# A change to a kernel

A Trainium2 kernel in raw Bass. Each change is traced through the code before it is run; then its result is given, and at the end why.

## The inputs

From the reference program:

~~~python
D_MODEL = 1024
BATCH = 1
SEQ = 512
DEPTH = 1
GRID_W = 64
CTX_LEN = 256
GLA_HEADS = 4
GLA_DK = 64
GLA_DV = 128
GLA_KEY = GLA_HEADS * GLA_DK
GLA_VAL = GLA_HEADS * GLA_DV
GLA_RANK = 16
GLA_CHUNK = 64
GATE_NORMALIZER = 16.0
POOL_WINDOWS = (2, 4, 8, 16)
POOL_GROUPS = 4
POOL_CH = 128
POOL_WIDTH = POOL_GROUPS * POOL_CH
N_BRANCHES = 2
N_EXPERTS = 16
D_EXPERT = 1024
EC_CAPACITY = 2
EPS = 1e-6
CTX_COLS = (GLA_KEY, GLA_VAL, GLA_RANK, GLA_RANK)
N_CTX_COLS = GLA_KEY + GLA_VAL + 2 * GLA_RANK
ALL_COLS = (N_CTX_COLS, GLA_KEY, GLA_VAL, POOL_WIDTH, N_BRANCHES * D_MODEL)
D_IN = N_CTX_COLS + GLA_KEY + GLA_VAL + POOL_WIDTH + N_BRANCHES * D_MODEL
DEPTH_2 = 2
HEAD_DIM = 64
ROPE_THETA = 10000.0
NORM_EPS = 1e-6
QUERY_BLOCK = 128
N_MEM = 256
SWA_HEADS = 8
SWA_KV_HEADS = 2
SWA_WINDOW = 128
NSA_HEADS = 8
NSA_KV_GROUPS = 2
NSA_CMP_BLOCK = 32
NSA_CMP_STRIDE = 16
NSA_SEL_BLOCK = 64
NSA_N_SEL = 16
NSA_WINDOW = 512
NSA_FORCE_BONUS = 1e4
MLA_HEADS = 8
N_BRANCH = 3
def setup_inputs(seed=0):
    out = dict(first_inputs(seed))
    for name, value in second_inputs(seed + 1).items():
        if name != "x":
            out[name + "_2"] = value
    return out
def setup_inputs(seed=0):
    import zlib
    import numpy as np
    out = dict(_drawn_inputs(seed))
    spreads = {}
    factors = {'ctx': 2.72,
     'c_ctx': 3.761,
     'norm1_g': 6.382,
     'norm2_g': 7.023,
     'b_decay': 6.935,
     'gla_norm_g': 8.0,
     'swa_sinks_2': 5.187,
     'nsa_pe_k_2': 8.0,
     'nsa_pe_v_2': 2.712,
     'mla_q_norm_2': 4.65,
     'mla_kv_norm_2': 2.802,
     'norm_xattn_2': 3.425}
    for name, (base, spread) in spreads.items():
        noise = np.random.default_rng([zlib.crc32(name.encode()), seed]).standard_normal(out[name].shape)
        drawn = base * np.exp(spread * noise) if base else spread * noise
        out[name] = jnp.asarray(drawn.astype(out[name].dtype))
    for name, factor in factors.items():
        out[name] = (out[name] * factor).astype(out[name].dtype)
    return out
~~~

## The kernel

This version passes the check below. Parts that the changes do not touch are left out, as marked.

~~~python
from contextlib import ExitStack
import concourse.bass as bass
from concourse import mybir
import numpy as np
F32 = mybir.dt.float32
I32 = mybir.dt.int32
U32 = mybir.dt.uint32
ALU = mybir.AluOpType
ACT = mybir.ActivationFunctionType
AX = mybir.AxisListType
P = 128
T, D, CTX, MEM = 512, 1024, 256, 256
KD, TT = D // P, T // P
DKH, DV, CHUNK = 64, 128, 64
WINDOWS = (2, 4, 8, 16)
ROWS, COLS = T // 64, 64
E, CAP, FE = 16, 2 * T // 16, 1024
LAYERS = 2
HEADS, HD = 8, 64
NCMP = (T - 32) // 16 + 1
FF = 2816
NFF = FF // P
MLA_D, MLA_R, MLA_C = 96, 384, 256
EPS = 1e-6
MASKED = -1e30
SLOT = 16
RING = 4
TILES_ONE = 384 + (4 + 2 + 1 + 2 + 4) * 8 + 32 + 8 * 2 * 12 + 64
TILES_EXPERT = 3 * 64
TILES_LAYER = ((5 + 2 + 6 + 1 + 5) * 8 + 32 + 64 + 24 + 16 + 8 + 3 * 8 * 12 + 64 + 4 * 32
               + NFF * 16 + NFF * 8)
def slots_of(tiles):
    return -(-tiles // (SLOT * RING)) * RING
SLOTS_ONE, SLOTS_EXPERT, SLOTS_LAYER = slots_of(TILES_ONE), TILES_EXPERT // SLOT, slots_of(TILES_LAYER)
SLOTS = SLOTS_ONE + E * SLOTS_EXPERT + LAYERS * SLOTS_LAYER
def numbered(stages):
    first, n = {}, 0
    for name, count in stages:
        first[name] = n
        n += count
    return first, n
ONE, N_ONE = numbered([
# ... lines 43 to 46 left out
LAY, N_LAY = numbered([
# ... lines 48 to 53 left out
BANKS = 3
BANK0 = 5
LAST_DOWN = max(t for t in range(8) if (LAY["down"] + t) % BANKS == 0)
def rope_order(n):
    order = [("raw", 0)]
    for j in range(n):
        if j + 1 < n:
            order.append(("raw", j + 1))
        order.append(("perm", j))
    return order
def columns(parts):
    at, n = {}, 0
    for name, width in parts:
        at[name] = (n, width)
        n += width
    return at, n
CST, N_CST = columns([("ident", P), ("ones", P), ("causal", P), ("recent", P), ("perm", P), ("permM", P),
# ... lines 71 to 73 left out
CSE, N_CSE = columns([("iota", CAP), ("cidx", 1), ("pairsel", 8 * P)])
# ... lines 75 to 81 left out
    def put(arr, at, name, v):
        o, w = at[name]
        arr[:, o:o + w] = v
# ... lines 85 to 125 left out
def two_blocks(nc, stream, xT_d, ctxT_d, memT_d, pos_d, cst_d, cs1_d, cse_d, inv_d, pr1_d, pr2_d, out_d):
    ctx = ExitStack()
    with ctx:
        def sb(name, shape, dt=F32):
            return ctx.enter_context(nc.sbuf_tensor(name, shape, dt))
        def sem(name):
            return ctx.enter_context(nc.semaphore(name))
        x = sb("x", [P, KD, T])
        h = sb("h", [P, KD, T])
        ring = sb("ring", [P, RING, SLOT * P])
        cst = sb("cst", [P, N_CST])
        gfinal = sb("gfinal", [P, KD])
        sq = sb("sq", [P, 2, T])
# ... lines 139 to 142 left out
        bank = ctx.enter_context(nc.psum_tensor("bank", [P, 8, 512], F32))
        ARENA = 28096
        arena = sb("arena", [P, ARENA])
        where = [0]
        def carve(n, dims=None, **sizes):
            a = arena[:, where[0]:where[0] + n]
            where[0] += n
            assert where[0] <= ARENA, where[0]
            return a.rearrange(dims, **sizes) if dims else a
# ... lines 152 to 156 left out
        c2 = carve(KD * 32, "p (k c) -> p k c", k=KD)
# ... lines 158 to 176 left out
        SS = poolreg.rearrange("p (d c e) -> p d c e", d=4, c=12)
# ... lines 178 to 188 left out
        xs_all = carve(8 * D, "p (e k c) -> p e k c", e=8, k=KD)
        yexp = xs_all.rearrange("p e k c -> p e (k c)")
# ... lines 191 to 204 left out
        pr2 = carve(N_PR2)
        Q = carve(4096, "p (m t) -> p m t", m=8)
        K = carve(4096, "p (m t) -> p m t", m=8)
        V = carve(2048)
# ... lines 209 to 211 left out
        OT = carve(2048, "p (m t) -> p m t", m=4)
# ... lines 213 to 218 left out
        cmpb = carve(32 * NCMP, "p (j c) -> p j c", j=32)
# ... lines 220 to 229 left out
        def c_(name):
            o, w = CST[name]
            return cst[:, o:o + w]
        def p1(name, i=None):
            o, w = PR1[name]
            return pr1[:, o:o + w] if i is None else pr1[:, o + i:o + i + 1]
        def p2(name, i=None):
            o, w = PR2[name]
            return pr2[:, o:o + w] if i is None else pr2[:, o + i:o + i + 1]
        def ce_(name):
            o, w = CSE[name]
            return cse[:, o:o + w]
        landed = [sem(f"landed{i}") for i in range(RING)]
        slot_read = sem("slot_read")
# ... lines 244 to 249 left out
        loaded_pr2 = sem("loaded_pr2")
# ... lines 251 to 254 left out
        squared, summed = sem("squared"), sem("summed")
# ... lines 256 to 293 left out
            def __init__(self, first, made_sem, taken_sem, base):
                self.first, self.made_sem, self.taken_sem, self.base = first, made_sem, taken_sem, base
            def no(self, name, t=0):
                return self.first[name] + t
            def bank(self, n):
                return bank[:, BANK0 + n % BANKS, :]
            def wait_made(self, eng, n):
                eng.wait_ge(self.made_sem, self.base + n + 1)
            def wait_taken(self, eng, n):
                eng.wait_ge(self.taken_sem, self.base + n + 1)
# ... lines 304 to 347 left out
        UNITS = units()
        N_UNITS = len(UNITS)
        SECTION = [[u for u in UNITS if u["sec"] == s] for s in range(4)]
        N_CMPU = sum(u["kind"] == "cmp" for u in UNITS)
        cmp_no = {u["n"]: i for i, u in enumerate(u for u in UNITS if u["kind"] == "cmp")}
        block = ctx.enter_context(nc.Block())
        @block.sync
        def _(sp):
            def load(j, s):
                sp.dma_start(ring[:, s, :], stream[bass.ds(j * RING + s, 1)].rearrange("a p n -> p (a n)")
                             ).then_inc(landed[s], 16)
            for s in range(RING):
                sp.dma_start(ring[:, s, :], stream[s]).then_inc(landed[s], 16)
            with sp.Fori(1, SLOTS // RING) as j:
                for s in range(RING):
                    sp.wait_ge(slot_read, j * RING + (s - RING + 1))
                    load(j, s)
        @block.tensor
        def _(pe):
            class Weights:
                def __init__(self, slots_before):
                    self.rot0, self.pos, self.seen, self.back = slots_before, 0, 0, 0
                    self.held = False
                def tile(self, n=1):
                    s = self.pos // SLOT
                    assert (self.pos + n - 1) // SLOT == s
                    if s == self.seen:
                        pe.wait_ge(landed[s % RING], self.rot0 * 16 + 16 * (s // RING + 1))
                        self.seen += 1
                    a = ring[:, s % RING, (self.pos % SLOT) * P:(self.pos % SLOT + n) * P]
                    self.pos += n
                    return a
                def pending(self):
                    if self.held:
                        return 0
                    done = self.pos // SLOT - self.back
                    self.back += done
                    return done
                def finish(self, tiles, slots):
                    assert self.pos == tiles, (self.pos, tiles)
                    while self.seen < slots:
                        pe.wait_ge(landed[self.seen % RING], self.rot0 * 16 + 16 * (self.seen // RING + 1))
                        pe.matmul(bank[0:2, 4, 0:2], ring[:, self.seen % RING, 0:2], ring[:, self.seen % RING, 0:2],
                                  start=True, stop=True)
                        self.seen += 1
                    n = slots - self.back
                    if n:
                        pe.drain().then_inc(slot_read, n)
            W = [None]
            N = [None]
            def mm(out, lhsT, rhs, start, stop, loose=False, hold=False):
                ins = pe.matmul(out, lhsT, rhs, start=start, stop=stop, skip_group_check=loose)
                return ins
            def release():
                n = W[0].pending()
                if n:
                    pe.drain().then_inc(slot_read, n)
            def begin(n):
                if n >= BANKS:
                    N[0].wait_taken(pe, n - BANKS)
                return N[0].bank(n)
            def gemm(n, rhs, nk, width=T, m=P, normed=None):
                b = begin(n)
                for k in range(nk):
                    if normed is not None:
                        pe.wait_ge(h_made, normed + k + 1)
                    ins = mm(b[0:m, 0:width], W[0].tile(), rhs(k), k == 0, k == nk - 1)
                ins.then_inc(N[0].made_sem, 1)
                release()
            def gemm_tok(n0, lhs, count, nk, width):
                quads = [W[0].tile(4) for _ in range(nk)]
                for m in range(count):
                    b = begin(n0 + m)
                    for k in range(nk):
                        ins = mm(b[:, 0:width], lhs(k, m), quads[k][:, 0:width], k == 0, k == nk - 1)
                    ins.then_inc(N[0].made_sem, 1)
                release()
            def rms_sum(n, sq0, nk, width=T):
                b = begin(n)
                for k in range(nk):
                    pe.wait_ge(squared, sq0 + k + 1)
                    ins = mm(b[:, 0:width], c_("ones"), sq[:, k % 2, 0:width], k == 0, k == nk - 1)
                    ins.then_inc(summed, 1)
                pe.drain().then_inc(N[0].made_sem, 1)
            W[0] = Weights(0)
            N[0] = Numbers(ONE, made1, taken1, 0)
            n1 = N[0].no
            pe.wait_ge(c2_ready, 1)
            def ada_step(b, k):
                for j in range(4):
                    ins = mm(b[32 * j:32 * j + 32, :], c2[:, k, :], W[0].tile(4), k == 0, k == KD - 1, loose=True)
                return ins
            ada_bank = begin(n1("ada"))
            for k in range(4):
                ada_step(ada_bank, k)
                release()
            rms_sum(n1("rms_x"), 0, KD)
            rms_sum(n1("rms_c"), KD, KD, CTX)
            for k in range(4, KD):
                ins = ada_step(ada_bank, k)
                if k < KD - 1:
                    release()
            ins.then_inc(made1, 1)
            release()
            N[0].wait_taken(pe, n1("ada"))
            b = begin(n1("adaT"))
            for q in range(4):
# ... lines 455 to 459 left out
                gemm(n1("pool", g), xh, KD, normed=0 if g == 0 else None)
            pe.wait_ge(h_made, 2 * KD)
            def gemm2(n):
                ws = [W[0].tile() for _ in range(KD)]
                for i, (src, w) in enumerate(((xh, T), (ch, CTX))):
                    b = begin(n + i)
                    for k in range(KD):
                        ins = mm(b[:, 0:w], ws[k], src(k), k == 0, k == KD - 1)
                    ins.then_inc(made1, 1)
                release()
            gemm2(n1("k", 0))
            gemm2(n1("k", 2))
            gemm2(n1("r"))
            gemm(n1("q", 0), xh, KD)
            gemm(n1("q", 1), xh, KD)
            quads = [W[0].tile(4) for _ in range(KD)]
            W[0].held = True
            def values(n, m):
                b = begin(n)
                for k in range(KD):
                    lhs = hc[:, k, P * m:P * m + P] if m < 2 else h[:, k, P * (m - 2):P * (m - 1)]
                    ins = mm(b, lhs, quads[k], k == 0, k == KD - 1)
                ins.then_inc(made1, 1)
# ... lines 483 to 485 left out
            for g in range(4):
                b = begin(n1("poolw", g))
                pe.wait_ge(pooled, g + 1)
                mm(b, pr1[:, pwo + P * g:pwo + P * (g + 1)], pT[:, g, :], True, True).then_inc(made1, 1)
            wuo = PR1["wup"][0]
            N[0].wait_taken(pe, n1("r", 1))
            for d in range(4):
# ... lines 493 to 495 left out
                       ).then_inc(made1, 1)
                values(n1("zk", 6 * d + 2), 2 + d)
                if d == 3:
                    W[0].held = False
                    release()
                gemm(n1("zk", 6 * d + 3), xh, KD)
                pe.wait_ge(kd_made, d + 1)
                for i, (a, b_) in enumerate(((0, 4), (4, 6))):
# ... lines 504 to 520 left out
            def intra(u):
                hh, m = u // 4, u % 4
                pe.wait_ge(masked, u + 1)
                for dr in range(2):
                    ins = mm(bank[:, hh, P * m:P * (m + 1)], vall[:, 2 + m, P * hh:P * (hh + 1)], pmask[:, u % 2, dr, :],
                             m == 0 and dr == 0, False, loose=True)
                ins.then_inc(intra_done, 1)
                r = slice(64 * (hh % 2), 64 * (hh % 2) + 64)
                for dr in range(2):
                    for c in (2 * m, 2 * m + 1):
                        i = 4 + c if dr == 0 else 11 - c
                        ins = mm(bank[:, hh, CHUNK * c:CHUNK * (c + 1)], SS[r, 2 * dr + hh // 2, i, :],
                                 qe[r, 2 * dr + hh // 2, CHUNK * c:CHUNK * (c + 1)], False,
                                 m == 3 and dr == 1 and c == 7, loose=True)
                if m == 3:
                    ins.then_inc(heads_done, 1)
            for u in range(17):
# ... lines 538 to 552 left out
            def merge(name, b_no, branches, rhs, first):
                for t in range(8):
                    gemm(N[0].no(name, 2 * (t * branches + b_no) + 0), xh, KD)
                    gemm(N[0].no(name, 2 * (t * branches + b_no) + 1), rhs, 4)
            for t in range(8):
                for b_no, rhs in enumerate((lambda k: oT[:, k, :], lambda k: mixT[:, k, :])):
                    it = 2 * t + b_no
                    if 1 <= it <= 8:
                        for k in (2 * ((it - 1) % 4), 2 * ((it - 1) % 4) + 1):
                            ins = ada_step(bank[:, 4 - (it - 1) // 4, :], k)
                            if k < KD - 1:
                                release()
                        if k == KD - 1:
                            ins.then_inc(late_made, 1)
                            release()
                    if it == 11:
                        pe.wait_ge(late_copied, 2)
                        for i in range(2):
# ... lines 571 to 578 left out
            N[0].wait_taken(pe, n1("merge", 31))
            for t in range(8):
                gemm(n1("out", t), lambda k: y[:, k, :], KD)
            W[0].finish(TILES_ONE, SLOTS_ONE)
            rms_sum(n1("rms_2"), 2 * KD, KD)
            pe.wait_ge(h_made, 3 * KD)
            for m in range(TT):
# ... lines 586 to 615 left out
                                 m == 0, m == TT - 1)
                    ins.then_inc(made1, 1)
            N[0].wait_taken(pe, n1("gather", 15))
            with pe.Fori(0, E // 2) as pair:
                W[0] = Weights(pair * (2 * SLOTS_EXPERT // RING) + SLOTS_ONE // RING)
                def both(b, lhs):
                    for k in range(8):
                        for j in range(2):
                            ins = mm(b[64 * j:64 * j + 64, :], lhs(k)[:, 64 * j:64 * j + 64], W[0].tile(4),
                                     k == 0, k == 7)
                        if k == 3:
                            release()
                    return ins
                pe.wait_ge(xs_taken, pair + 1)
                for half in range(2):
                    both(bank[:, half, :], lambda k: xsT[:, k, :]).then_inc(gate_made, 1)
                    release()
                    both(bank[:, 2 + half, :], lambda k: xsT[:, k, :]).then_inc(up_made, 1)
                    release()
                for half in range(2):
                    pe.wait_ge(a_ready, pair * 2 + (half + 1))
                    for k in range(4):
                        ins = pe.transpose(bank[:, 4 + half, P * k:P * k + P],
                                           acts[:, P * (4 * half + k):P * (4 * half + k) + P], c_("ident"))
                    ins.then_inc(a_turned, 1)
                pe.wait_ge(aT_ready, pair * 2 + 2)
                for half in range(2):
                    both(bank[:, 6 + half, :], lambda k: aT[:, k, :]).then_inc(y_made, 1)
                    release()
                W[0].finish(2 * TILES_EXPERT, 2 * SLOTS_EXPERT)
            pe.wait_ge(y_taken, E)
            so = CSE["pairsel"][0]
            for p in range(8):
                for i, src in enumerate((slot, affT)):
                    b = begin(n1("selw", 2 * p + i))
                    mm(b, cse[0:E, so + P * p:so + P * p + P], src, True, True).then_inc(made1, 1)
            N[0].wait_taken(pe, n1("selw", 15))
            for t in range(8):
                b = begin(n1("scatter", t))
                for p in range(8):
                    ins = mm(b, yexp[:, p, P * t:P * t + P], selw[:, p, :], p == 0, p == 7)
                ins.then_inc(made1, 1)
            rms_sum(n1("rms_f"), 3 * KD, KD)
            with pe.Fori(0, LAYERS) as l:
                W[0] = Weights(l * (SLOTS_LAYER // RING) + (SLOTS_ONE + E * SLOTS_EXPERT) // RING)
                N[0] = Numbers(LAY, made2, taken2, l * N_LAY)
                no = N[0].no
                ub = l * N_UNITS
                sq0 = l * SQ_LAYER + SQ_ONE
                def rope(name, n_tiles, rhs, nk, perm, raw, m=P, normed=None):
                    for i, (what, j) in enumerate(rope_order(n_tiles)):
                        if what == "raw":
                            gemm(no(name, i), rhs, nk, normed=normed if i == 0 else None)
                        else:
                            b = begin(no(name, i))
                            N[0].wait_taken(pe, no(name, rope_order(n_tiles).index(("raw", j))))
                            mm(b[0:m, :], c_(perm)[0:m, 0:m], raw(j)[0:m], True, True).then_inc(made2, 1)
# ... lines 673 to 717 left out
                def merge(b_no):
                    for t in range(8):
                        gemm(no(f"merge{b_no}", 2 * t), xh, KD)
                        gemm(no(f"merge{b_no}", 2 * t + 1), lambda k: OT[:, k, :], 4)
# ... lines 722 to 732 left out
                for i in range(2):
                    b = begin(no("cmp", i))
                    pe.wait_ge(blocks_made, l * 2 + i + 1)
                    for j in range(32):
                        ins = mm(b[:, 0:NCMP], W[0].tile(), cmpb[:, j, :], j == 0, j == 31)
                    ins.then_inc(made2, 1)
                    release()
                pe.wait_ge(cmp_silu, l * 2 + 2)
                b = begin(no("cmp", 2))
                mm(b[:, 0:NCMP], p2("w2k"), cmp1[:, 0, 0:NCMP], True, True).then_inc(made2, 1)
                b = begin(no("cmp", 3))
                mm(b[0:NCMP, 0:P], cmp1[:, 1, 0:NCMP], p2("w2v"), True, True).then_inc(made2, 1)
                N[0].wait_taken(pe, no("cmp", 3))
                attend(1)
# ... lines 747 to 782 left out
                N[0].wait_taken(pe, no("gu", 2 * NFF - 1))
                for t in range(8):
                    gemm(no("down", t), lambda k: act_ff[:, k, :], NFF)
                W[0].finish(TILES_LAYER, SLOTS_LAYER)
            rms_sum_final = Numbers({"rms_final": 0}, made1, taken1, N_ONE)
            N[0] = rms_sum_final
            b = bank[:, BANK0, :]
            pe.wait_ge(x_made, LAYERS * KD + LAST_DOWN + 1)
            for k in range(KD):
                pe.wait_ge(squared, SQ_ONE + LAYERS * SQ_LAYER + k + 1)
                mm(b, c_("ones"), sq[:, k % 2, :], k == 0, k == KD - 1).then_inc(summed, 1)
            pe.drain().then_inc(made1, 1)
        @block.scalar
        def _(act):
# ... lines 797 to 801 left out
            act.dma_start(yflat[:, 0:2048], inv_d).then_inc(loaded_inv, 16)
            def squares(src, nk, base, width=T, ready=None):
                for k in range(nk):
                    if ready is not None:
                        ready(k)
                    n = base + k
                    if not (isinstance(n, int) and n < 2):
                        act.wait_ge(summed, n - 1)
                    act.activation(sq[:, k % 2, 0:width], src(k), ACT.Square).then_inc(squared, 1)
            def inv_root(N, n, slot_, features, width=T):
                N.wait_made(act, n)
                act.activation(rstd[:, slot_, 0:width], N.bank(n)[:, 0:width], ACT.Ln, bias=c_("eps"),
                               scale=1.0 / features).then_inc(N.taken_sem, 1)
                act.drain()
                act.activation(rstd[:, slot_, 0:width], rstd[:, slot_, 0:width], ACT.Exp, scale=-0.5
                               ).then_inc(rstd_made, 1)
            N = Numbers(ONE, made1, taken1, 0)
# ... lines 819 to 860 left out
            def gates(N, name, count, func, base, out=None):
                for t in range(count):
                    N.wait_made(act, N.no(name, 2 * t))
                    if t >= 2:
                        N.wait_taken(act, N.no(name, 2 * t - 3))
                    act.activation(sig[:, t % 2, :], N.bank(N.no(name, 2 * t)), func).then_inc(gates_made, 1)
# ... lines 867 to 876 left out
                act.wait_ge(ang_made, i + 1)
                act.activation(c_t, s_, ACT.Sin, scale=0.5)
                act.activation(s_, s_, ACT.Sin).then_inc(sin_made, 1)
            with act.Fori(0, E // 2) as pair:
                for half in range(2):
                    act.wait_ge(gate_made, pair * 2 + (half + 1))
                    act.activation(sg[:, half, :], bank[:, half, :], ACT.Silu).then_inc(silu_made, 1)
                for half in range(2):
                    act.wait_ge(a_turned, pair * 2 + (half + 1))
                    act.activation(aT[:, 4 * half:4 * half + 4, :].rearrange("p k c -> p (k c)"),
                                   bank[:, 4 + half, :], ACT.Copy).then_inc(aT_ready, 1)
            squares(lambda k: x[:, k, :], KD, 3 * KD, ready=lambda k: N.wait_taken(act, n1("scatter", k)))
            inv_root(N, n1("rms_f"), 0, D)
            with act.Fori(0, LAYERS) as l:
                N = Numbers(LAY, made2, taken2, l * N_LAY)
                no = N.no
                ub = l * N_UNITS
# ... lines 894 to 923 left out
                                           bank[:, 7, :].rearrange("p (k t) -> p k t", k=4), ACT.Copy
                                           ).then_inc(taken2, 1)
                act.wait_ge(x_made, l * KD + 1)
                act.dma_start(pr2, pr2_d[bass.ds(l, 1)].rearrange("a p n -> p (a n)")).then_inc(loaded_pr2, 16)
                squares(lambda k: x[:, k, :], KD, sq0, ready=lambda k: act.wait_ge(x_made, l * KD + k + 1))
                inv_root(N, no("rms_mix"), 0, D)
                N.wait_taken(act, no("v", 3))
# ... lines 931 to 972 left out
        def _(pool):
            pool.memset(c2, 0.0).then_inc(c2_zero, 1)
            pool.memset(poolreg, 0.0)
            pool.drain().then_inc(pool_zero, 1)
            pool.wait_ge(loaded_inv, 16)
            for g, w in enumerate(WINDOWS):
                pool.wait_ge(pool_in, g + 1)
                u = pu[g].rearrange("p (r c) -> p r c", r=ROWS)
                src, at, lo = u, 0, 0
                s = 1
                lo, hi = 0, 80
                while s < w:
                    dst = pa[at][:, 0:640].rearrange("p (r c) -> p r c", r=ROWS)
                    a, b = (1, 0) if s == 1 else (s // 2, s // 2)
                    lo, hi = lo + a, hi - b
                    pool.tensor_tensor(dst[:, :, lo:hi], src[:, :, lo - a:hi - a], src[:, :, lo + b:hi + b], ALU.add)
                    pool.drain()
                    src, at, s = dst, 1 - at, 2 * s
                base = [pa[i].rearrange("p (r c) -> p r c", c=80)[:, :, 0:64] for i in range(2)]
                if at == 1:
                    keep = pa[1][:, 0:640].rearrange("p (r c) -> p r c", r=ROWS)
                    pool.tensor_copy(keep[:, :, 8:72], src[:, :, 8:72])
                    pool.drain()
                    src = keep
                pool.memset(pa[0], 0.0)
                pool.drain()
                pool.tensor_copy(base[0][:, 8:16, :], src[:, :, 8:72])
                pool.drain()
                src, at, s, lo, hi = base[0], 1, 1, 0, 24
                while s < w:
                    dst = base[at]
                    a, b = (1, 0) if s == 1 else (s // 2, s // 2)
                    lo, hi = lo + a, hi - b
                    pool.tensor_tensor(dst[:, lo:hi, :], src[:, lo - a:hi - a, :], src[:, lo + b:hi + b, :], ALU.add)
                    pool.drain()
                    src, at, s = dst, 1 - at, 2 * s
                out = pT[:, g, :].rearrange("p (r c) -> p r c", r=ROWS)
                pool.tensor_tensor(out, src[:, 8:16, :], inv[:, g, :].rearrange("p (r c) -> p r c", r=ROWS), ALU.mult)
                pool.drain()
                pool.tensor_tensor(out, out, u[:, :, 8:72], ALU.subtract).then_inc(pooled, 1)
        @block.vector
        def _(dve):
            dr = dve.drain
            N = Numbers(ONE, made1, taken1, 0)
            n1 = N.no
            def take(N, n, out, src=None, m=P, width=512):
                N.wait_made(dve, n)
                dve.tensor_copy(out, N.bank(n)[0:m, 0:width] if src is None else src).then_inc(N.taken_sem, 1)
            def norm(src, dst, gain, slot_, nk, width=T, shift=None, inc=None):
                for k in range(nk):
                    ins = dve.scalar_tensor_tensor(out=dst(k), in0=src(k), scalar=gain(k), in1=rstd[:, slot_, 0:width],
                                                   op0=ALU.mult, op1=ALU.mult)
                    if shift is None and inc is not None:
                        ins.then_inc(inc, 1)
                if shift is not None:
                    dr()
                    for k in range(nk):
                        ins = dve.tensor_scalar(dst(k), dst(k), shift(k), None, ALU.add)
                        if inc is not None:
                            ins.then_inc(inc, 1)
# ... lines 1033 to 1036 left out
            def modulations(i, turned_):
                return dve.tensor_tensor(mods[:, 16 * i:16 * i + 16, :].rearrange("p (j q) c -> p j q c", j=4),
                                         turned_.rearrange("p (q j r) -> p j q r", q=4, j=4)[:, :, :, 0:2],
                                         p1("ada_b")[:, 16 * i:16 * i + 16].rearrange("p (j q c) -> p j q c", j=4, c=1)
                                         .to_broadcast([P, 4, 4, 2]), ALU.add)
            def gain(i, at, c, g):
                dve.scalar_tensor_tensor(out=amp[:, i, :], in0=mods[:, at:at + 8, c], scalar=1.0, in1=p1(g),
                                         op0=ALU.add, op1=ALU.mult)
# ... lines 1045 to 1244 left out
            TWO_PI = 2 * np.pi
            MAGIC = 12582912.0
# ... lines 1247 to 1267 left out
            def experts(pair, y_of_pair):
                for half in range(2):
                    dve.wait_ge(up_made, pair * 2 + (half + 1))
                    dve.wait_ge(silu_made, pair * 2 + (half + 1))
                    dve.tensor_tensor(acts[:, 512 * half:512 * half + 512], sg[:, half, :], bank[:, 2 + half, :],
                                      ALU.mult).then_inc(a_ready, 1)
                dr()
                for half in range(2):
                    dve.wait_ge(y_made, pair * 2 + (half + 1))
                    dve.tensor_copy(top8[:, half:half + 1], bank[0:E, 6 + half, 0:1])
                    dve.tensor_copy(y_of_pair[:, :, 512 * half:512 * half + 512],
                                    bank[:, 6 + half:7 + half, :]).then_inc(y_taken, 1)
                dr()
            with dve.Fori(0, E // 2 - 1) as pair:
                experts(pair, yexp[:, bass.ds(pair, 1), :])
                dve.tensor_copy(xsT.rearrange("p k c -> p (k c)"),
                                xs_all[:, bass.ds(pair + 1, 1), :, :].rearrange("p e k c -> p (e k c)")
                                ).then_inc(xs_taken, 1)
            experts(E // 2 - 1, yexp[:, E // 2 - 1:E // 2, :])
            for p in range(8):
# ... lines 1288 to 1300 left out
            dr()
            dve.tensor_copy(tables, tables_early)
            dr()
            with dve.Fori(0, LAYERS) as l:
                N = Numbers(LAY, made2, taken2, l * N_LAY)
                no = N.no
                ub = l * N_UNITS
# ... lines 1308 to 1323 left out
                def attend(sec):
                    us = SECTION[sec]
                    c8 = lambda u: slice(u["n"] % 8, u["n"] % 8 + 1)
                    for s in range(len(us) + 4):
                        now = us[s] if s < len(us) else None
                        if now:
                            n, nk = now["n"], now["nk"]
                            S = bank[:, n % 3, :]
# ... lines 1332 to 1378 left out
                        if s >= 4:
                            u = us[s - 4]
                            n = u["n"]
                            O = bank[:, 5 + n % 2, u["vc"]:u["vc"] + u["w"]]
# ... lines 1383 to 1415 left out
                def blocks(i, name):
                    src = K[:, 2 + i, :]
                    win = bass.AP(tensor=src.tensor, offset=src.offset, ap=[list(src.ap[0]), [1, 32], [16, NCMP]])
                    dve.tensor_tensor(cmpb, win, p2(name).rearrange("p (j o) -> p j o", o=1)
                                      .to_broadcast([P, 32, NCMP]), ALU.add).then_inc(blocks_made, 1)
# ... lines 1421 to 1458 left out
                def residual(name, tell=False):
                    for t in range(8):
                        n = no(name, t)
                        N.wait_made(dve, n)
                        dve.tensor_tensor(x[:, t, :], N.bank(n), x[:, t, :], ALU.add).then_inc(taken2, 1)
                        if tell:
                            dr().then_inc(x_made, 1)
# ... lines 1466 to 1487 left out
SQ_ONE, SQ_LAYER = 4 * KD, 37
H_ONE, H_LAYER = 3 * KD, 4 * KD
R_ONE, R_LAYER = 4, 6
G_LAYER = 24 + NFF
def weight_stream(w):
    stream = np.zeros((SLOTS, P, SLOT * P), np.float32)
    at = [0]
    def put(block, tiles=1):
        s, c = divmod(at[0], SLOT)
        stream[s, 0:block.shape[0], c * P:c * P + block.shape[1]] = block
        at[0] += tiles
    def fm(m, c0, k=KD, width=P):
        for i in range(k):
            put(m[P * i:P * i + P, c0:c0 + width])
    def columns_of(m, parts):
        return np.concatenate([m[:, a:b] for a, b in parts], axis=1)
    def quads(m, k):
        for i in range(k):
            put(m[P * i:P * i + P], 4)
    def align(slots):
        at[0] = slots * SLOT
    ada, win = w["ada_w"][0], w["w_in"][0]
    def modulation_rows(i, k):
        for j in range(4):
            put(ada[P * k:P * k + P, 512 * (4 * i + j):512 * (4 * i + j + 1)], 4)
# ... lines 1513 to 1547 left out
        def head_pairs(c0):
            for t in range(4):
                fm(columns_of(win, [(c0 + 64 * t, c0 + 64 * t + 64), (c0 + 64 * t + 256, c0 + 64 * t + 320)]), 0)
        def merge(b, name):
            for t in range(8):
                fm(win, 2744 + 1024 * b + P * t)
                fm(w[name][l], P * t, 4)
# ... lines 1555 to 1596 left out
def feature_major(a):
    return np.ascontiguousarray(a.T.reshape(-1, P, a.shape[0]).transpose(1, 0, 2))
def tiles_of(v):
    return v.reshape(-1, P).T
def small_weights(w):
    p1 = np.zeros((P, N_PR1), np.float32)
    def put(arr, at, name, v):
        o, n = at[name]
        arr[:, o:o + n] = v
# ... lines 1606 to 1628 left out
def kernel(**inputs):
# ... lines 1630 to 1642 left out
    args = [nc.dram_tensor(name, a.shape, mybir.dt.from_np(a.dtype), kind="ExternalInput").ap()
            for name, a in arrays.items()]
    args.append(nc.dram_tensor("outT", (P, KD, T), F32, kind="ExternalOutput").ap())
# ... lines 1646 to 1649 left out
~~~

## The check

Each version is built for the chip and then run in the instruction-level simulator with its race detector on. The run must end, and the outputs must be finite and agree with the reference within bounds. A version can fail by a data race, a semaphore race, a deadlock, NaN or inf, wrong values, a read of memory that it has not written, or a refusal by the build. The simulator fills memory that was never written with NaN and refuses most reads of bytes that still belong to an earlier tile.

## Change 1, to the kernel above

~~~diff
--- before.py
+++ after.py
@@ -30,7 +30,7 @@
 TILES_LAYER = ((5 + 2 + 6 + 1 + 5) * 8 + 32 + 64 + 24 + 16 + 8 + 3 * 8 * 12 + 64 + 4 * 32
                + NFF * 16 + NFF * 8)
 def slots_of(tiles):
-    return -(-tiles // (SLOT * RING)) * RING
+    return -(-tiles // SLOT)
 SLOTS_ONE, SLOTS_EXPERT, SLOTS_LAYER = slots_of(TILES_ONE), TILES_EXPERT // SLOT, slots_of(TILES_LAYER)
 SLOTS = SLOTS_ONE + E * SLOTS_EXPERT + LAYERS * SLOTS_LAYER
 def numbered(stages):
@@ -353,55 +353,40 @@
         block = ctx.enter_context(nc.Block())
         @block.sync
         def _(sp):
-            def load(j, s):
-                sp.dma_start(ring[:, s, :], stream[bass.ds(j * RING + s, 1)].rearrange("a p n -> p (a n)")
-                             ).then_inc(landed[s], 16)
-            for s in range(RING):
-                sp.dma_start(ring[:, s, :], stream[s]).then_inc(landed[s], 16)
-            with sp.Fori(1, SLOTS // RING) as j:
-                for s in range(RING):
-                    sp.wait_ge(slot_read, j * RING + (s - RING + 1))
-                    load(j, s)
+            for s in range(SLOTS):
+                if s >= RING:
+                    sp.wait_ge(slot_read, s - RING + 1)
+                sp.dma_start(ring[:, s % RING, :], stream[s]).then_inc(landed[s % RING], 16)
         @block.tensor
         def _(pe):
             class Weights:
-                def __init__(self, slots_before):
-                    self.rot0, self.pos, self.seen, self.back = slots_before, 0, 0, 0
-                    self.held = False
+                def __init__(self):
+                    self.pos, self.seen, self.back, self.owed = 0, 0, 0, 0
                 def tile(self, n=1):
                     s = self.pos // SLOT
                     assert (self.pos + n - 1) // SLOT == s
                     if s == self.seen:
-                        pe.wait_ge(landed[s % RING], self.rot0 * 16 + 16 * (s // RING + 1))
+                        pe.wait_ge(landed[s % RING], 16 * (s // RING + 1))
                         self.seen += 1
                     a = ring[:, s % RING, (self.pos % SLOT) * P:(self.pos % SLOT + n) * P]
                     self.pos += n
                     return a
-                def pending(self):
-                    if self.held:
-                        return 0
-                    done = self.pos // SLOT - self.back
-                    self.back += done
-                    return done
-                def finish(self, tiles, slots):
-                    assert self.pos == tiles, (self.pos, tiles)
-                    while self.seen < slots:
-                        pe.wait_ge(landed[self.seen % RING], self.rot0 * 16 + 16 * (self.seen // RING + 1))
-                        pe.matmul(bank[0:2, 4, 0:2], ring[:, self.seen % RING, 0:2], ring[:, self.seen % RING, 0:2],
-                                  start=True, stop=True)
-                        self.seen += 1
-                    n = slots - self.back
-                    if n:
-                        pe.drain().then_inc(slot_read, n)
-            W = [None]
+                def done(self):
+                    n = self.pos // SLOT - self.back
+                    self.back += n
+                    self.owed += n
+                def align(self, slots):
+                    self.pos = -(-self.pos // SLOT) * SLOT
+                    assert self.pos == slots * SLOT, (self.pos, slots)
+                    self.done()
+            W = Weights()
             N = [None]
-            def mm(out, lhsT, rhs, start, stop, loose=False, hold=False):
+            def mm(out, lhsT, rhs, start, stop, loose=False, free=True):
                 ins = pe.matmul(out, lhsT, rhs, start=start, stop=stop, skip_group_check=loose)
+                if W.owed and free and not stop:
+                    ins.then_inc(slot_read, W.owed)
+                    W.owed = 0
                 return ins
-            def release():
-                n = W[0].pending()
-                if n:
-                    pe.drain().then_inc(slot_read, n)
             def begin(n):
                 if n >= BANKS:
                     N[0].wait_taken(pe, n - BANKS)
@@ -411,44 +396,43 @@
                 for k in range(nk):
                     if normed is not None:
                         pe.wait_ge(h_made, normed + k + 1)
-                    ins = mm(b[0:m, 0:width], W[0].tile(), rhs(k), k == 0, k == nk - 1)
+                    ins = mm(b[0:m, 0:width], W.tile(), rhs(k), k == 0, k == nk - 1)
                 ins.then_inc(N[0].made_sem, 1)
-                release()
+                W.done()
             def gemm_tok(n0, lhs, count, nk, width):
-                quads = [W[0].tile(4) for _ in range(nk)]
+                quads = [W.tile(4) for _ in range(nk)]
                 for m in range(count):
                     b = begin(n0 + m)
                     for k in range(nk):
                         ins = mm(b[:, 0:width], lhs(k, m), quads[k][:, 0:width], k == 0, k == nk - 1)
                     ins.then_inc(N[0].made_sem, 1)
-                release()
+                W.done()
             def rms_sum(n, sq0, nk, width=T):
                 b = begin(n)
                 for k in range(nk):
                     pe.wait_ge(squared, sq0 + k + 1)
-                    ins = mm(b[:, 0:width], c_("ones"), sq[:, k % 2, 0:width], k == 0, k == nk - 1)
+                    ins = mm(b[:, 0:width], c_("ones"), sq[:, k % 2, 0:width], k == 0, k == nk - 1, free=False)
                     ins.then_inc(summed, 1)
                 pe.drain().then_inc(N[0].made_sem, 1)
-            W[0] = Weights(0)
             N[0] = Numbers(ONE, made1, taken1, 0)
             n1 = N[0].no
             pe.wait_ge(c2_ready, 1)
             def ada_step(b, k):
                 for j in range(4):
-                    ins = mm(b[32 * j:32 * j + 32, :], c2[:, k, :], W[0].tile(4), k == 0, k == KD - 1, loose=True)
+                    ins = mm(b[32 * j:32 * j + 32, :], c2[:, k, :], W.tile(4), k == 0, k == KD - 1, loose=True)
                 return ins
             ada_bank = begin(n1("ada"))
             for k in range(4):
                 ada_step(ada_bank, k)
-                release()
+                W.done()
             rms_sum(n1("rms_x"), 0, KD)
             rms_sum(n1("rms_c"), KD, KD, CTX)
             for k in range(4, KD):
                 ins = ada_step(ada_bank, k)
                 if k < KD - 1:
-                    release()
+                    W.done()
             ins.then_inc(made1, 1)
-            release()
+            W.done()
             N[0].wait_taken(pe, n1("ada"))
             b = begin(n1("adaT"))
             for q in range(4):
@@ -460,20 +444,19 @@
                 gemm(n1("pool", g), xh, KD, normed=0 if g == 0 else None)
             pe.wait_ge(h_made, 2 * KD)
             def gemm2(n):
-                ws = [W[0].tile() for _ in range(KD)]
+                ws = [W.tile() for _ in range(KD)]
                 for i, (src, w) in enumerate(((xh, T), (ch, CTX))):
                     b = begin(n + i)
                     for k in range(KD):
                         ins = mm(b[:, 0:w], ws[k], src(k), k == 0, k == KD - 1)
                     ins.then_inc(made1, 1)
-                release()
+                W.done()
             gemm2(n1("k", 0))
             gemm2(n1("k", 2))
             gemm2(n1("r"))
             gemm(n1("q", 0), xh, KD)
             gemm(n1("q", 1), xh, KD)
-            quads = [W[0].tile(4) for _ in range(KD)]
-            W[0].held = True
+            quads = [W.tile(4) for _ in range(KD)]
             def values(n, m):
                 b = begin(n)
                 for k in range(KD):
@@ -496,8 +479,7 @@
                        ).then_inc(made1, 1)
                 values(n1("zk", 6 * d + 2), 2 + d)
                 if d == 3:
-                    W[0].held = False
-                    release()
+                    W.done()
                 gemm(n1("zk", 6 * d + 3), xh, KD)
                 pe.wait_ge(kd_made, d + 1)
                 for i, (a, b_) in enumerate(((0, 4), (4, 6))):
@@ -523,7 +505,7 @@
                 pe.wait_ge(masked, u + 1)
                 for dr in range(2):
                     ins = mm(bank[:, hh, P * m:P * (m + 1)], vall[:, 2 + m, P * hh:P * (hh + 1)], pmask[:, u % 2, dr, :],
-                             m == 0 and dr == 0, False, loose=True)
+                             m == 0 and dr == 0, False, loose=True, free=False)
                 ins.then_inc(intra_done, 1)
                 r = slice(64 * (hh % 2), 64 * (hh % 2) + 64)
                 for dr in range(2):
@@ -531,7 +513,7 @@
                         i = 4 + c if dr == 0 else 11 - c
                         ins = mm(bank[:, hh, CHUNK * c:CHUNK * (c + 1)], SS[r, 2 * dr + hh // 2, i, :],
                                  qe[r, 2 * dr + hh // 2, CHUNK * c:CHUNK * (c + 1)], False,
-                                 m == 3 and dr == 1 and c == 7, loose=True)
+                                 m == 3 and dr == 1 and c == 7, loose=True, free=False)
                 if m == 3:
                     ins.then_inc(heads_done, 1)
             for u in range(17):
@@ -561,10 +543,10 @@
                         for k in (2 * ((it - 1) % 4), 2 * ((it - 1) % 4) + 1):
                             ins = ada_step(bank[:, 4 - (it - 1) // 4, :], k)
                             if k < KD - 1:
-                                release()
+                                W.done()
                         if k == KD - 1:
                             ins.then_inc(late_made, 1)
-                            release()
+                            W.done()
                     if it == 11:
                         pe.wait_ge(late_copied, 2)
                         for i in range(2):
@@ -579,7 +561,7 @@
             N[0].wait_taken(pe, n1("merge", 31))
             for t in range(8):
                 gemm(n1("out", t), lambda k: y[:, k, :], KD)
-            W[0].finish(TILES_ONE, SLOTS_ONE)
+            W.align(SLOTS_ONE)
             rms_sum(n1("rms_2"), 2 * KD, KD)
             pe.wait_ge(h_made, 3 * KD)
             for m in range(TT):
@@ -616,22 +598,21 @@
                                  m == 0, m == TT - 1)
                     ins.then_inc(made1, 1)
             N[0].wait_taken(pe, n1("gather", 15))
-            with pe.Fori(0, E // 2) as pair:
-                W[0] = Weights(pair * (2 * SLOTS_EXPERT // RING) + SLOTS_ONE // RING)
+            for pair in range(E // 2):
                 def both(b, lhs):
                     for k in range(8):
                         for j in range(2):
-                            ins = mm(b[64 * j:64 * j + 64, :], lhs(k)[:, 64 * j:64 * j + 64], W[0].tile(4),
+                            ins = mm(b[64 * j:64 * j + 64, :], lhs(k)[:, 64 * j:64 * j + 64], W.tile(4),
                                      k == 0, k == 7)
                         if k == 3:
-                            release()
+                            W.done()
                     return ins
                 pe.wait_ge(xs_taken, pair + 1)
                 for half in range(2):
                     both(bank[:, half, :], lambda k: xsT[:, k, :]).then_inc(gate_made, 1)
-                    release()
+                    W.done()
                     both(bank[:, 2 + half, :], lambda k: xsT[:, k, :]).then_inc(up_made, 1)
-                    release()
+                    W.done()
                 for half in range(2):
                     pe.wait_ge(a_ready, pair * 2 + (half + 1))
                     for k in range(4):
@@ -641,8 +622,8 @@
                 pe.wait_ge(aT_ready, pair * 2 + 2)
                 for half in range(2):
                     both(bank[:, 6 + half, :], lambda k: aT[:, k, :]).then_inc(y_made, 1)
-                    release()
-                W[0].finish(2 * TILES_EXPERT, 2 * SLOTS_EXPERT)
+                    W.done()
+            W.align(SLOTS_ONE + E * SLOTS_EXPERT)
             pe.wait_ge(y_taken, E)
             so = CSE["pairsel"][0]
             for p in range(8):
@@ -656,8 +637,7 @@
                     ins = mm(b, yexp[:, p, P * t:P * t + P], selw[:, p, :], p == 0, p == 7)
                 ins.then_inc(made1, 1)
             rms_sum(n1("rms_f"), 3 * KD, KD)
-            with pe.Fori(0, LAYERS) as l:
-                W[0] = Weights(l * (SLOTS_LAYER // RING) + (SLOTS_ONE + E * SLOTS_EXPERT) // RING)
+            for l in range(LAYERS):
                 N[0] = Numbers(LAY, made2, taken2, l * N_LAY)
                 no = N[0].no
                 ub = l * N_UNITS
@@ -734,9 +714,9 @@
                     b = begin(no("cmp", i))
                     pe.wait_ge(blocks_made, l * 2 + i + 1)
                     for j in range(32):
-                        ins = mm(b[:, 0:NCMP], W[0].tile(), cmpb[:, j, :], j == 0, j == 31)
+                        ins = mm(b[:, 0:NCMP], W.tile(), cmpb[:, j, :], j == 0, j == 31)
                     ins.then_inc(made2, 1)
-                    release()
+                    W.done()
                 pe.wait_ge(cmp_silu, l * 2 + 2)
                 b = begin(no("cmp", 2))
                 mm(b[:, 0:NCMP], p2("w2k"), cmp1[:, 0, 0:NCMP], True, True).then_inc(made2, 1)
@@ -783,14 +763,14 @@
                 N[0].wait_taken(pe, no("gu", 2 * NFF - 1))
                 for t in range(8):
                     gemm(no("down", t), lambda k: act_ff[:, k, :], NFF)
-                W[0].finish(TILES_LAYER, SLOTS_LAYER)
+                W.align(SLOTS_ONE + E * SLOTS_EXPERT + (l + 1) * SLOTS_LAYER)
             rms_sum_final = Numbers({"rms_final": 0}, made1, taken1, N_ONE)
             N[0] = rms_sum_final
             b = bank[:, BANK0, :]
             pe.wait_ge(x_made, LAYERS * KD + LAST_DOWN + 1)
             for k in range(KD):
                 pe.wait_ge(squared, SQ_ONE + LAYERS * SQ_LAYER + k + 1)
-                mm(b, c_("ones"), sq[:, k % 2, :], k == 0, k == KD - 1).then_inc(summed, 1)
+                mm(b, c_("ones"), sq[:, k % 2, :], k == 0, k == KD - 1, free=False).then_inc(summed, 1)
             pe.drain().then_inc(made1, 1)
         @block.scalar
         def _(act):
@@ -877,7 +857,7 @@
                 act.wait_ge(ang_made, i + 1)
                 act.activation(c_t, s_, ACT.Sin, scale=0.5)
                 act.activation(s_, s_, ACT.Sin).then_inc(sin_made, 1)
-            with act.Fori(0, E // 2) as pair:
+            for pair in range(E // 2):
                 for half in range(2):
                     act.wait_ge(gate_made, pair * 2 + (half + 1))
                     act.activation(sg[:, half, :], bank[:, half, :], ACT.Silu).then_inc(silu_made, 1)
@@ -887,7 +867,7 @@
                                    bank[:, 4 + half, :], ACT.Copy).then_inc(aT_ready, 1)
             squares(lambda k: x[:, k, :], KD, 3 * KD, ready=lambda k: N.wait_taken(act, n1("scatter", k)))
             inv_root(N, n1("rms_f"), 0, D)
-            with act.Fori(0, LAYERS) as l:
+            for l in range(LAYERS):
                 N = Numbers(LAY, made2, taken2, l * N_LAY)
                 no = N.no
                 ub = l * N_UNITS
@@ -924,7 +904,7 @@
                                            bank[:, 7, :].rearrange("p (k t) -> p k t", k=4), ACT.Copy
                                            ).then_inc(taken2, 1)
                 act.wait_ge(x_made, l * KD + 1)
-                act.dma_start(pr2, pr2_d[bass.ds(l, 1)].rearrange("a p n -> p (a n)")).then_inc(loaded_pr2, 16)
+                act.dma_start(pr2, pr2_d[l]).then_inc(loaded_pr2, 16)
                 squares(lambda k: x[:, k, :], KD, sq0, ready=lambda k: act.wait_ge(x_made, l * KD + k + 1))
                 inv_root(N, no("rms_mix"), 0, D)
                 N.wait_taken(act, no("v", 3))
@@ -1278,10 +1258,10 @@
                     dve.tensor_copy(y_of_pair[:, :, 512 * half:512 * half + 512],
                                     bank[:, 6 + half:7 + half, :]).then_inc(y_taken, 1)
                 dr()
-            with dve.Fori(0, E // 2 - 1) as pair:
-                experts(pair, yexp[:, bass.ds(pair, 1), :])
+            for pair in range(E // 2 - 1):
+                experts(pair, yexp[:, pair:pair + 1, :])
                 dve.tensor_copy(xsT.rearrange("p k c -> p (k c)"),
-                                xs_all[:, bass.ds(pair + 1, 1), :, :].rearrange("p e k c -> p (e k c)")
+                                xs_all[:, pair + 1:pair + 2, :, :].rearrange("p e k c -> p (e k c)")
                                 ).then_inc(xs_taken, 1)
             experts(E // 2 - 1, yexp[:, E // 2 - 1:E // 2, :])
             for p in range(8):
@@ -1301,7 +1281,7 @@
             dr()
             dve.tensor_copy(tables, tables_early)
             dr()
-            with dve.Fori(0, LAYERS) as l:
+            for l in range(LAYERS):
                 N = Numbers(LAY, made2, taken2, l * N_LAY)
                 no = N.no
                 ub = l * N_UNITS
~~~

### Trace

1. Hunks in order.
- `slots_of` drops the rounding to a multiple of RING: stream size, SLOTS_ONE, SLOTS_LAYER.
- The sync queue becomes an unrolled loop over SLOTS: ring, `landed[s % RING]`, `slot_read`.
- `Weights` becomes one object; `rot0`, `held`, `pending` and `finish` go; `done`, `align` and `owed` come.
- `mm` puts the `slot_read` increment on a later matmul that is `free` and not `stop`; `release` with its drain goes.
- `gemm`, `gemm_tok`, `rms_sum`, `ada_step`, `gemm2` use the new names; `rms_sum` passes `free=False`.
- Around `values`: `W[0].held = True` and `W[0].held = False` are deleted.
- `intra`: `free=False` on both matmul loops.
- Merge and out: `W.done()`, then `W.align(SLOTS_ONE)`.
- Experts, layers and pr2 on PE, ACT and DVE: Python loops in place of Fori; `bass.ds` becomes plain indices.
- Final norm: `free=False`.

2. `slots_of`. TILES_ONE = 384 + 13*8 + 32 + 192 + 64 = 776, so 776/16 = 48.5 gives 49 slots (52 before). TILES_EXPERT gives 12. TILES_LAYER = 152 + 32 + 64 + 24 + 16 + 8 + 288 + 64 + 128 + 352 + 176 = 1304, 81.5, so 82 slots (84 before). `align` rounds 776 up to 784 = 49*16, which meets its assertion. The host's use of these constants is partly left out; the names are shared. Slot s sits in ring position s % 4 on both sides, with `landed` value 16*(s//4+1) on both sides. No mismatch.

3. Sync loop. Slot s >= 4 waits `slot_read >= s-3`. s=4 waits for 1, s=16 for 13, s=18 for 15. The old wait was `j*RING + s - RING + 1`, the same number. Each `landed` semaphore has one DMA in flight, because slot s+4 is issued only after slot s has been reported read, and that report follows the wait for its landing. The count of 16 per DMA agrees with the Trainium skill's DMA page. This part closes, provided a slot is really read out when it is reported.

4. Is an increment on a later matmul a sound report for earlier ones? The TensorE page of the Trainium skill says matmuls start and complete in program order, and the PSUM page says an increment attached to an engine instruction fires on completion. A report on the first matmul after the last read of a slot therefore covers that slot. The question becomes whether every counted slot has had its last read when `done` runs.

5. Can `owed` starve the loader? First ada steps: each k uses 4*4 = 16 tiles, one slot. k=0: `done` gives owed 1; k=1's first matmul carries it. After k=3 owed is 1; `rms_sum` is not free, so it stays. k=4 needs slot 4, `slot_read >= 1`, while 3 is already there. At k=7 all four matmuls are `stop`, so owed from k=6 stays and becomes 2 after the last `done`; `slot_read` is 6. Pool gemm 0 needs slot 8, `slot_read >= 5`: met, and its k=0 matmul raises it to 8. No hang.
Experts: `both` uses 64 tiles, 4 slots, with `done` at k=3 and after the end. The first half's 2 slots ride on k=4; the last 2 ride on the next `both`'s first matmul, whose slot s needs `slot_read >= s-3` while s-2 is there. No hang. A down gemm has 22 tiles, at most 3 slots, reported by the next gemm's k=0. That closes too.

6. Double increments on one matmul: in `gemm`, `gemm2`, `values` and `both` the matmul that receives `made1` or its like is the stop one, and `mm` skips stop ones. `ada_step`'s returned matmul gets `made1` only at k=7, a stop. `rms_sum` and `intra` are excluded by `free=False`. The matmuls in attend are left out.

7. The deleted `held`. Old code: `pending` returned 0 while `held` was set, so no slot was reported between the load of `quads` and `d == 3`. New `done` is
`n = self.pos // SLOT - self.back`
and has no such condition. Are the `quads` slots counted before their last read? Tile positions: ada ends at 128; pool 4*8 gives 160; `k` 16 gives 176; `r` 8 gives 184; `q` 16 gives 200. `quads = [W.tile(4) for _ in range(KD)]` takes 200 to 231: slot 12 holds quads[0] and quads[1], slot 13 holds quads[2] to quads[5], slot 14 holds quads[6] and quads[7]. These are ring positions 0, 1, 2.

8. Reports up to that point: after `q` 0, pos is 192, `done` sets back to 12, and `q` 1's first matmul brings `slot_read` to 12. `q` 1 ends at 200; 200//16 = 12, nothing more. `quads` needs slots up to 14, which require 11: loaded.

9. Loop d=0: `values(n1("zk", 2), 2)` reads all eight quads. Then `gemm(n1("zk", 3), xh, KD)` takes tiles 232 to 239 in slot 14 and calls `W.done()`: 240//16 = 15, back was 12, so owed is 3. Slots 12, 13 and 14 are now due to be reported. (If the left-out lines 493 to 495 take stream tiles, the count would only come out earlier; TILES_ONE's `4` gemms after `q` match the four zk gemms.)

10. Who carries owed 3? At the latest `values(n1("zk", 8), 3)` at d=1: its k=0 matmul has stop False and default `free=True`. Lines between are partly left out, and could only carry it sooner. That matmul raises `slot_read` to 15. At that moment the k=1 to k=7 matmuls of d=1 still have to read quads[1] to quads[7], and d=2 and d=3 each have to read all eight quads.

11. Loader: s=16 waits 13, s=17 waits 14, s=18 waits 15. All three pass at that increment, and DMAs write `ring[:, 0, :]`, `ring[:, 1, :]`, `ring[:, 2, :]`, which are the bytes of slots 12, 13, 14. Does anything else hold these DMAs back? Sync has only the `slot_read` wait; slot 15 was issued at 12. Does PE wait for anything before rereading `quads`? `values` uses the saved access patterns and calls no `tile`, so it waits on no `landed`. The `W.done()` under `if d == 3:` comes too late.

12. Could the reads all finish before the DMA writes, by some semaphore? d=2's `values` depends on `begin`'s `taken1` and on gate arithmetic, none of which sync observes. The DMA write and the matmul reads of the ring are unordered on every schedule. quads contents would also be stream slots 16 to 18, so later values would be wrong as well.

13. Remaining hunks, briefly. `pr2_d[l]` loads the same row as before. `xs_all[:, pair + 1:pair + 2, :, :]` runs to index 7 of 8 at pair=6; `yexp[:, pair:pair + 1, :]` likewise stays inside. Semaphore targets with a Python l and pair equal those with the loop register. These close.

14. Weighing. The one fault found is the early report of slots 12 to 14, reached in the first section, long before experts and layers, and certain on every schedule. The race detector is expected to meet the loader's write to the ring against `values` reads before any output is compared. Wrong values would follow only behind it. The forecast is a data race.

Verdict before the run: it fails with a data race (chance of passing: 4 in 100).

### Result

The version failed with a data race.

~~~text
RaceCondition: Single-core race (core 0)
WRITE(ring) without proper synchronization with prior op READ(ring) which is PE instruction #196, but this WRITE is only synchronized with PE instructions through #195. The current op is SDMA packets on HWDGE queue of SP (qSPDynamicHW) engines 0,1,2,3,4,5,6,7,8,9,10,11,12,13,14,15 (#16 on engine 0).
Prior Instruction I-1133 :  PE Matmult out=[dt.float32@bank_set+2560:[[4096, 128], [1, 512]]] in=[dt.float32@ring_set+1536:[[8192, 128], [1, 512]], dt.float32@h_set+640:[[4096, 128], [1, 128]]] start_tensor_calc=False stop_tensor_calc=False tile_size=(128, 128) tile_position=(0, 0) 
Current Instruction I-81 :  SP DMACopy wait:S[slot_read]>=13 out=[dt.float32@ring_set:[[8192, 128], [1, 2048]]] in=[dt.float32@in_stream_set+4194304:[[2048, 128], [1, 2048]]] queue=qSPDynamicHW mode=Copy oob_is_err=True cce_op=AluOpType.bypass single_packet=False ant_dge_precooked=True  update:S[landed0]+=16
~~~

## Trying a fix

Steps 8 to 11 found it. The DMA waiting `slot_read>=13` loads slot 16 (4194304 = 16*128*2048) over ring position 0. PE #196 still reads `ring_set+1536`, quads[1], for `values` m=3 (`h_set+640`); #195 carried the report. The repair must hold quads' slots until d == 3.

~~~diff
--- before.py
+++ after.py
@@ -363,4 +363,5 @@
                 def __init__(self):
                     self.pos, self.seen, self.back, self.owed = 0, 0, 0, 0
+                    self.held = False
                 def tile(self, n=1):
                     s = self.pos // SLOT
@@ -373,4 +374,6 @@
                     return a
                 def done(self):
+                    if self.held:
+                        return
                     n = self.pos // SLOT - self.back
                     self.back += n
@@ -458,4 +461,5 @@
             gemm(n1("q", 1), xh, KD)
             quads = [W.tile(4) for _ in range(KD)]
+            W.held = True
             def values(n, m):
                 b = begin(n)
@@ -480,5 +484,8 @@
                 values(n1("zk", 6 * d + 2), 2 + d)
                 if d == 3:
+                    W.held = False
                     W.done()
+                    pe.drain().then_inc(slot_read, W.owed)
+                    W.owed = 0
                 gemm(n1("zk", 6 * d + 3), xh, KD)
                 pe.wait_ge(kd_made, d + 1)
~~~

While held, `slot_read` stays 12, enough for slot 15, which serves the zk gemms to tile 255. Restoring `held` alone would deadlock: at d == 3 four slots are owed, and the next gemm waits for slot 16 before any matmul can carry them. The drain reports 16 after the last quads read. Elsewhere at most three slots stay unreported at a load wait. The remaining risk is a second fault in later unrolled sections or left-out lines. Chance of passing: 85 in 100.

The patched version passed the check.

The pass confirms both parts together: the slots of `quads` stay unreported until d == 3, and the loader still advances. The patch cures the fault. It gives up loads of slots 16 to 19 during the held stretch and keeps one drain of those the change removed. The deadlock without the drain was reckoned, not run, and "at most three slots" elsewhere rests partly on left-out lines; the patched version was not run on a chip.

## Why change 1 failed

A slot may be reported only after its last read; this follows from the loader's lines, which overwrite a slot once the count allows it. Before the change, `pending` returned 0 while `held` was set, and `release` drained PE before reporting. The change dropped both; the race comes from the first, because a report on a later matmul still covers the matmuls before it, as step 4 says.

The same race is open on a chip: by the Trainium skill's overview engines run in parallel and order only by semaphores, and d=2 and d=3 reread these bytes.

The trace in hindsight. Steps 7 to 11 hold and decided it. Step 9 allowed for left-out lines 493 to 495; the message settles that the carrier was the d=1 `values` k=0 matmul. Step 6 rests partly on left-out attend matmuls, step 2 on the host's left-out use of the constants; the patched version's pass is consistent with both, in the simulator.

To carry over. When slot release goes by a position counter, check for tiles fetched once and reread after later fetches: the slots that hold them must stay unreported until their last read. Then check that the withheld report goes out before the next wait that needs it.
